# A change to a kernel

A Trainium2 kernel in raw Bass. Each change is traced through the code before it is run; then its result is given, and at the end why.

## The inputs

From the reference program:

~~~python
D_MODEL = 1024
BATCH = 1
SEQ = 1024
DEPTH = 1
N_META = 16
EPS = 1e-6
POOL_WINDOWS = (2, 4, 8, 16)
N_POOL_GROUPS = 4
D_POOL = D_MODEL // 2
POOL_GROUP = D_POOL // N_POOL_GROUPS
N_HEADS = 8
D_LAT = D_MODEL // 8
N_IDX_HEADS = 8
D_IDX = 32
INDEX_SCALE = (N_IDX_HEADS ** -0.5) * (D_IDX ** -0.5)
ATTN_SCALE = D_LAT ** -0.5
Q_BLOCK = 128
TOP_K_MAX = 256
D_CONV = D_MODEL // 2
CONV_WIDTH = 3
N_BRANCH = 3
D_FF = -(-8 * D_MODEL // (3 * 256)) * 256
SPLITS = (D_POOL, N_HEADS * D_LAT, D_LAT, N_IDX_HEADS * D_IDX, D_IDX,
          N_IDX_HEADS, D_CONV, D_CONV, D_CONV, N_BRANCH * D_MODEL)
N_IN = sum(SPLITS)
MEM_LEN = 256
HEAD_DIM = 64
CHUNK = 128
A_GROUPS = 4
A_WIDTH = D_MODEL // 2
A_GROUP_W = A_WIDTH // A_GROUPS
SWA_HEADS = 4
SWA_KV_HEADS = 2
SWA_WIDTH = SWA_HEADS * HEAD_DIM
SWA_KV_WIDTH = SWA_KV_HEADS * HEAD_DIM
WINDOW = 128
MEM_HEADS = 4
MEM_WIDTH = MEM_HEADS * HEAD_DIM
MIX_WIDTH = A_WIDTH + SWA_WIDTH + MEM_WIDTH
N_BUCKETS = 32
NEG = -1e30
def setup_inputs(seed=0):
    out = dict(first_inputs(seed))
    for name, value in second_inputs(seed + 1).items():
        if name != "x":
            out[name + "_2"] = value
    return out
def setup_inputs(seed=0):
    import zlib
    import numpy as np
    out = dict(_drawn_inputs(seed))
    spreads = {}
    factors = {'b_gate': 8.0,
     'kv_norm_g': 3.459,
     'mem_norm_g_2': 8.0,
     'v_norm_g_2': 17.576,
     'v_norm_b_2': 41.808,
     'attn_sinks_2': 129.772,
     'b_spatial_2': 5.51,
     'rel_bias_2': 28.044}
    for name, (base, spread) in spreads.items():
        noise = np.random.default_rng([zlib.crc32(name.encode()), seed]).standard_normal(out[name].shape)
        drawn = base * np.exp(spread * noise) if base else spread * noise
        out[name] = __import__('jax').numpy.asarray(drawn.astype(out[name].dtype))
    for name, factor in factors.items():
        out[name] = (out[name] * factor).astype(out[name].dtype)
    return out
~~~

## The kernel

This version passes the check below. Parts that the changes do not touch are left out, as marked.

~~~python
from contextlib import ExitStack
import numpy as np
import concourse.bass as bass
from concourse import mybir
ALU = mybir.AluOpType
ACT = mybir.ActivationFunctionType
F32 = mybir.dt.float32
F32R = mybir.dt.float32r
P = 128
D = 1024
KD = D // P
S = 1024
META = 16
T = S + META
# ... lines 15 to 22 left out
NB = S // P
# ... lines 24 to 80 left out
def second_plan():
# ... lines 82 to 103 left out
    for k in range(KD):
        panel(("wout", k), 2 * NB if k == KD - 1 else 0)
# ... lines 106 to 120 left out
def build(nc, I, out, scratch):
# ... lines 122 to 165 left out
    with ExitStack() as ctx:
# ... lines 167 to 174 left out
        x_hi = place("x_hi", [P, KD, T], F32R)
        x_lo = place("x_lo", [P, KD, T], F32R)
# ... lines 177 to 180 left out
        SC_AT = [sum(block_keys(a) for a in range(b)) for b in range(NB + 1)]
        score = place("score", [P, SC_AT[NB]], F32)
# ... lines 183 to 193 left out
        w_tok = place("w_tok", [P, NB, 8], F32)
# ... lines 195 to 216 left out
        osum = place("osum", [P, 3, NB], F32)
# ... lines 218 to 278 left out
        def xb(low, prod, k):
# ... lines 280 to 282 left out
            return (x_lo if low else x_hi)[:, m + k, t0:t0 + BANK]
# ... lines 284 to 298 left out
        def sr(low, s):
            k = s % SLOTS
            if s >= 5 * HJ - 1:
                return (x_lo if low else x_hi)[:, k, BANK:S]
            return x_hi[:, k, 0:BANK] if not low else x_lo[:, k, 0:BANK] if k < 4 else x_hi[:, k + 2, 0:BANK]
# ... lines 304 to 309 left out
        RS = 1152 + 2 * KD * T * 4 + 6 * KD * P * 4
# ... lines 311 to 313 left out
        vln_lo = place("vln_lo", [P, NB, BANK], F32R, RA + 16 * S)
        vd_hi = place("vd_hi", [P, NB, 2, P], F32R, RA)
        vd_lo = place("vd_lo", [P, NB, 2, P], F32R, RA + 8 * S)
        kd_hi = place("kd_hi", [P, 2, S], F32R, RA + 16 * S)
        kd_lo = place("kd_lo", [P, 2, S], F32R, RA + 24 * S)
        wy = place("wy", [P, NB, BANK], F32, RA)
        mem_junk = place("mem_junk", [P, 2, D], F32, W_RAW + 16 * S)
        av_s = place("av_s", [P, 4, S], F32, RB)
        vln_hi = place("vln_hi", [P, NB, BANK], F32R, RB + 16 * S)
# ... lines 323 to 326 left out
        x2_tok = place("x2_tok", [P, NB, D], F32, RB)
        yz = place("yz", [P, KD, S], F32, RS)
# ... lines 329 to 359 left out
        ps = ctx.enter_context(nc.psum_tensor("ps", [P, 8, BANK], F32))
# ... lines 361 to 381 left out
        trans_full, pthi_done, ptlo_done, pv_step = sem("trans_full"), sem("pthi_done"), sem("ptlo_done"), sem("pv_step")
# ... lines 383 to 397 left out
        pvg_done = sem("pvg_done")
# ... lines 399 to 405 left out
        SCORES = [(b, k0 + ch * w, w, hg) for b in range(NB) for k0, nch, w in pieces(b) for ch in range(nch) for hg in range(2)]
# ... lines 407 to 415 left out
        GROUPS = [(b, g) for b in range(NB) for g in range(2)]
# ... lines 417 to 458 left out
        mqhi_done, MQHI_0 = qhi_done, NB
# ... lines 460 to 489 left out
        yloa_done, YLOA_0 = mlo_done, 2 * KD
        vlnlo_done, VLNLO_0 = pooled_done, 4
        kdlo_done, KDLO_0 = brlo_done, 12
        ylob_done, YLOB_0 = qlo_done, NB
# ... lines 494 to 516 left out
        UNITS2 = [(b, kind) for b in range(NB) for kind in range(2)]
        def key_chunks(n):
            return [1] if n == 0 else [0, 1]
        TURN_AT = {t: i for i, t in enumerate((n, kc) for n in range(len(UNITS2)) for kc in key_chunks(n))}
# ... lines 521 to 610 left out
        def _(sp):
# ... lines 612 to 779 left out
            for key in PANELS2[6:]:
# ... lines 781 to 785 left out
                if key == ("wout", 2):
                    for n in range(4):
                        sp.wait_ge(x2_store[n], 32)
                    sp.wait_ge(lg_full, LG_0 + len(UNITS2))
# ... lines 790 to 792 left out
                    sp.wait_ge(pv_full, PV_0 + len(UNITS2))
                    sp.dma_start(fg_row[:, :], I["final_g"].partition_broadcast(P)).then_inc(x2_load, 16)
            for b in range(NB):
# ... lines 796 to 801 left out
        def _(pe):
# ... lines 803 to 860 left out
            def first_tile(kind, j, group, between=None):
# ... lines 862 to 865 left out
                for k in range(KD):
                    for i, (w, r) in enumerate(((w_hi, x_hi), (w_hi, x_lo), (w_lo, x_hi))):
# ... lines 868 to 881 left out
            for m in range(2):
                product(("qi", m), x_hi, x_lo, REAL)
# ... lines 884 to 889 left out
            for r in range(NB):
# ... lines 891 to 904 left out
            def scored_product(kind, m, chunks):
# ... lines 906 to 908 left out
                product((kind, m), x_hi, x_lo, chunks, behind=behind)
# ... lines 910 to 929 left out
            for m in range(KD):
                product(("g0", m), x_hi, x_lo, REAL)
# ... lines 932 to 934 left out
            for m in range(4):
                product(("cc", m), x_hi, x_lo, FULL)
                product(("cu", m), x_hi, x_lo, FULL)
                product(("cb", m), x_hi, x_lo, REAL)
            for m in range(KD):
                product(("g2", m), x_hi, x_lo, REAL)
# ... lines 941 to 957 left out
            def dense(i, parts=(0, 1)):
# ... lines 959 to 975 left out
                for k in [k for part in parts for k in range(4 * part, 4 * part + 4)]:
                    for e, (w, r) in enumerate(((w_hi, x_hi), (w_hi, x_lo), (w_lo, x_hi))):
# ... lines 978 to 1029 left out
            for m in range(KD):
                product(("wb1", m), x_hi, x_lo, [(BANK, BANK)])
# ... lines 1032 to 1039 left out
            for h in range(2):
                for m in range(KD):
                    product(("wo%d" % h, m), x_hi, x_lo, [HALF[h]], ready=KD * h if m == 0 else None)
# ... lines 1043 to 1160 left out
            def panel2(key):
                for j, (t0, w) in enumerate(HALF):
                    linear(key, j, x_hi, x_lo, t0, w)
# ... lines 1164 to 1170 left out
            def both_panels(j, t0):
# ... lines 1172 to 1175 left out
                for k in range(KD):
                    pe.wait_ge(nlo_odd if k % 2 else nlo_even, 4 * j + k // 2 + 1)
                    for m in range(2):
                        for i, (wt, r) in enumerate(((w_hi, x_hi), (w_hi, x_lo), (w_lo, x_hi))):
# ... lines 1180 to 1186 left out
            linear(("au", 0), 0, x_hi, x_lo, 0, BANK)
# ... lines 1188 to 1203 left out
            linear(("au", 1), 0, x_hi, x_lo, 0, BANK)
# ... lines 1205 to 1225 left out
            for m in range(4):
                linear(("av", m), 0, x_hi, x_lo, 0, BANK, (lambda: turn_values(2 * m - 1)) if m else None)
                linear(("av", m), 1, x_hi, x_lo, BANK, BANK)
                turn_values(2 * m)
            linear(("au", 2), 0, x_hi, x_lo, 0, BANK, lambda: turn_values(7))
# ... lines 1231 to 1234 left out
            linear(("au", 2), 1, x_hi, x_lo, BANK, BANK)
            spatial(0)
            linear(("au", 3), 0, x_hi, x_lo, 0, BANK)
            spatial(1)
            spatial(2)
            linear(("au", 3), 1, x_hi, x_lo, BANK, BANK)
            spatial(3)
            spatial(4)
            linear(("sk", 0), 0, x_hi, x_lo, 0, BANK)
            spatial(5)
            spatial(6)
            linear(("sk", 0), 1, x_hi, x_lo, BANK, BANK)
            spatial(7)
            panel2(("sv", 0))
            pe.wait_ge(svf_done, SVF_0 + 2)
            for n in range(2):
                b = upper(("svt", n))
                for c in range(4):
                    mm = pe.transpose(ps[:, b, P * c:P * c + P], sv_f[:, BANK * n + P * c:BANK * n + P * c + P], ident[:, :])
                mm.then_inc(up_full, 1)
            for kind in ("sq", "mq"):
                for m in range(2):
                    panel2((kind, m))
            for m in range(4, 8):
                panel2(("z", m))
            pe.wait_ge(sqlo_done, SQLO_0 + 4)
            pe.wait_ge(mqlo_done, MQLO_0 + 4)
            pe.wait_ge(kdlo_done, KDLO_0 + 1)
            pe.wait_ge(mklo_done, MKLO_0 + 2)
            pe.wait_ge(svlo_done, SVLO_0 + 4)
            pe.wait_ge(sp_sum, SPSUM_0 + 8)
            pe.wait_ge(mvtlo_done, MVTLO_0 + 1)
            def logits2(n):
                blk, kind = UNITS2[n]
                if n >= 1:
                    pe.wait_ge(e2_done, E2_0 + 4 * n)
                q_parts, k_parts = ((mq_hi, mq_lo), (mk_hi, mk_lo)) if kind else ((sq_hi, sq_lo), (kd_hi, kd_lo))
                a, z = (0, MEM) if kind else (P * max(blk - 1, 0), P * blk + P)
                for c, (i, (x, y)), u in [(c, e, u) for c in range(2) for e in enumerate(((0, 0), (0, 1), (1, 0))) for u in range(2)]:
                        r0, h = DH * u, 2 * c + u
                        o = 2 * P * c + 2 * P - (z - a)
                        mm = pe.matmul(ps[:, 4 + h % 2, o:o + z - a], q_parts[x][r0:r0 + DH, c, P * blk:P * blk + P],
                                       k_parts[y][r0:r0 + DH, c, a:z], start=i == 0, stop=i == 2)
                mm.then_inc(lg_full, 1)
            def turn2(n):
                pe.wait_ge(pn_done, PN_0 + 4 * n + 4)
                for kc in key_chunks(n):
                    if n >= 1 and (n - 1, kc) in TURN_AT:
                        pe.wait_ge(p2lo_done, P2LO_0 + TURN_AT[n - 1, kc] + 1)
                    for h in range(4):
                        mm = pe.transpose(ps[:, 6 + kc, P * h:P * h + P], p_s[:, n % 2, 2 * (h % 2) + h // 2, P * kc:P * kc + P], ident[:, :])
                    mm.then_inc(pt_full, 1)
            def values2(n):
                blk, kind = UNITS2[n]
                if n >= 1:
                    pe.wait_ge(pvg_done, 2 * n)
                pe.wait_ge(p2lo_done, P2LO_0 + TURN_AT[n, 1] + 1)
                for c in range(2):
                    chunks = key_chunks(n)
                    for kc in chunks:
                        if kind:
                            v_hi, v_lo = mv_hi[:, kc, P * c:P * c + P], mv_lo[:, kc, P * c:P * c + P]
                        else:
                            v_hi, v_lo = vd_hi[:, blk - 1 + kc, c, :], vd_lo[:, blk - 1 + kc, c, :]
                        for i, (a, r) in enumerate(((v_hi, p2_hi), (v_hi, p2_lo), (v_lo, p2_hi))):
                            mm = pe.matmul(ps[:, 3, 2 * P * c:2 * P * c + 2 * P], a, r[:, kc, 2 * P * c:2 * P * c + 2 * P],
                                           start=kc == chunks[0] and i == 0, stop=kc == chunks[-1] and i == 2)
                mm.then_inc(pv_full, 1)
            logits2(0)
            for n in range(len(UNITS2)):
                if n + 1 < len(UNITS2):
                    logits2(n + 1)
                turn2(n)
                linear(("z", n // 4), n % 4, x_hi, x_lo, 2 * P * (n % 4), 2 * P)
                values2(n)
            def out_step(half, k, b):
                hi, lo = out_weights(k)
                for i, (y, w) in enumerate(((x_hi, hi), (x_lo, hi), (x_hi, lo))):
                    mm = pe.matmul(ps[:, b, :], y[:, k, P * b:P * b + P], w[:, half * BANK:half * BANK + BANK],
                                   start=k == 0 and i == 0, stop=k == KD - 1 and i == 2)
                return mm
# ... lines 1316 to 1322 stand in the diff
            for b in range(NB):
                pe.wait_ge(wy_done, WY_0 + b + 1)
                for k in range(KD):
                    mm = out_step(1, k, b)
                mm.then_inc(lin_full, 1)
        @block.scalar
        def _(act):
            def split(p):
                if p >= PB2 + len(PANELS2):
                    return
                act.wait_ge(raw_load[p % 2], 16 * (p // 2 + 1))
                if p >= 2:
                    act.wait_ge(lin_full, through(p - 2))
                act.copy(w_hi[:, p % 2, 0:width(p)], w_raw[:, p % 2, 0:width(p)]).then_inc(whi_done, 1)
            def split_behind(key):
                split(PANEL_AT[key] + 2)
            def tile(key, j):
                act.wait_ge(lin_full, TILE_AT[key, j] + 1)
                return tile_bank(key, j)
            for name, row in VEC.items():
                n = int(np.prod(I[name].shape)) // P
                a = I[name]
                a = a.rearrange("(n p) -> n p", p=P) if len(a.shape) == 1 else (
                    a[0].rearrange("(n p) -> n p", p=P) if len(a.shape) == 2 else a[0].rearrange("t (n p) -> (t n) p", p=P))
                act.dma_start(vec_rows[row:row + n, :], a).then_inc(vec_load, 16)
            act.wait_ge(vec_full, 1)
            act.copy(vec[:, :], ps[:, 7, 0:rows]).then_inc(vec_ready, 1)
            def squared(r):
                k = tile_rows(r)
                act.wait_ge(x_load[r], 32 if r == 0 else 16)
                if r >= 2:
                    act.wait_ge(sq_done, r - 1)
                act.activation(junk[0:k, r % 2, :], x_tok[0:k, r, :], ACT.Square, accum_out=ss[0:k, r:r + 1]).then_inc(sq_done, 1)
            for gi, (t0, tiles, w) in enumerate(XGROUPS):
                for r in tiles:
                    squared(r)
                if gi == 1:
                    for c in range(4):
                        act.wait_ge(xr_full, KD + c + 1)
                        act.copy(xt_f[:, c, BANK:2 * BANK], ps[:, c, :]).then_inc(xr_act, 1)
                k = tile_rows(tiles[0])
                act.wait_ge(inv_done, gi + 1)
                act.activation(rstd[0:k, tiles[0]:tiles[-1] + 1], rstd[0:k, tiles[0]:tiles[-1] + 1], ACT.Sqrt).then_inc(rt_done, 1)
            act.wait_ge(xr_full, 2 * KD + 1)
            act.copy(xt_f[:, :, 2 * BANK:T], ps[:, 3, 0:P].rearrange("p (c t) -> p c t", t=META)).then_inc(xr_act, 1)
            split(0)
            split(1)
            act.wait_ge(vec_ready, 1)
            n = 0
            for t0, tiles, w in XGROUPS:
                for c in range(KD):
                    act.wait_ge(xt_full, n + 1)
                    act.activation(x_hi[:, c, t0:t0 + w], ps[:, 4 + n % 4, 0:w], ACT.Copy, scale=v("norm1_g", c)).then_inc(xhi_done, 1)
                    n += 1
            for j, (t0, w) in enumerate(FULL):
                b = tile(("c", 0), j)
                act.activation(c_sq[:, t0:t0 + w], ps[:, b, 0:w], ACT.Square).then_inc(csq_done, 1)
                act.copy(c_raw[:, t0:t0 + w], ps[:, b, 0:w]).then_inc(craw_done, 1)
            split_behind(("c", 0))
            for j, (t0, w) in enumerate(FULL):
                b = tile(("kw", 0), j)
                real = max(t0, META)
                act.copy(w_row[32:40, real - META:t0 + w - META], ps[32:40, b, real - t0:w])
                act.copy(ki_f[0:32, t0:t0 + w], ps[0:32, b, 0:w]).then_inc(kif_done, 1)
            split_behind(("kw", 0))
            for m in range(2):
                for j, (t0, w) in enumerate(HALF):
                    b = tile(("qi", m), j)
                    act.copy(qi_hi[:, m, t0:t0 + w], ps[:, b, 0:w]).then_inc(qihi_done, 1)
                split_behind(("qi", m))
            act.wait_ge(ki_copies, 48)
            act.copy(ki_hi[:, :], ki_f[:, :]).then_inc(kihi_done, 1)
            b = tile(("wtok", 0), 0)
            act.mul(w_tok[:, :, :], ps[:, b, 0:64].rearrange("p (r h) -> p r h", h=8), IDX_SCALE).then_inc(wtok_done, 1)
            def rectified(kind, m, j, half):
                for n in scores_behind(kind, m, j, half):
                    w = SCORES[n][2]
                    for r in range(4):
                        act.wait_ge(pair_full, n + 1)
                        if n:
# ... lines 1403 to 1533 left out
            for g, (blk, hg) in enumerate(GROUPS):
# ... lines 1535 to 1556 left out
                if hg == 0 and blk + 2 < NB:
# ... lines 1558 to 1771 left out
            def u_tile(m, j):
                t0, w = HALF[j]
                b = tile2(("au", m), j)
                act.activation(yz[:, m, t0:t0 + w], ps[:, b, :], ACT.Gelu_apprx_tanh).then_inc(au_done, 1)
# ... lines 1776 to 1866 left out
            for m in range(4, 8):
                for j, (t0, w) in enumerate(HALF):
                    b = tile2(("z", m), j)
                    act.activation(yz[:, m, t0:t0 + w], ps[:, b, :], ACT.Silu).then_inc(zs_done, 1)
                behind2(("z", m))
            def exps2(n):
                blk, kind = UNITS2[n]
# ... lines 1874 to 1884 left out
            for n in range(len(UNITS2)):
# ... lines 1886 to 1890 left out
                if n + 1 < len(UNITS2):
# ... lines 1892 to 1902 left out
            def y_high(m):
                act.wait_ge(zt_done, min(2 * m + 2, NB))
                if m >= 4:
                    act.wait_ge(pvg_done, 2 * len(UNITS2))
                act.copy(x_hi[:, m, 0:S], yz[:, m, :]).then_inc(yhi_done, 1)
            def out_high(k):
                p = AT2["wout", k]
                act.wait_ge(raw_load[p % 2], 16 * (p // 2 + 1))
                if k < 4:
                    act.wait_ge(lg_full, LG_0 + len(UNITS2))
                else:
                    act.wait_ge(yloa_done, YLOA_0 + (2 if k < 6 else 4))
                    act.wait_ge(ylob_done, YLOB_0 + (2 if k < 6 else 4))
# ... lines 1916 to 1926 left out
            for b in range(NB):
                act.wait_ge(lin_full, TICK2[("wout", KD - 1), b] + 1)
                act.copy(wy[:, b, :], ps[:, b, :]).then_inc(wy_done, 1)
            for b in range(NB):
# ... lines 1931 to 1934 left out
            for b in range(NB):
                act.wait_ge(lin_full, TICK2[("wout", KD - 1), NB + b] + 1)
                if b < 2:
                    act.wait_ge(wysq_done, WYSQ_0 + NB - 1 + b)
# ... lines 1939 to 1944 left out
        def _(dve):
# ... lines 1946 to 1965 left out
            for t0, tiles, w in XGROUPS:
                for c in range(KD):
                    dve.wait_ge(xhi_done, n + 1)
                    dve.scalar_tensor_tensor(out=x_lo[:, c, t0:t0 + w], in0=ps[:, 4 + n % 4, 0:w], scalar=v("norm1_g", c),
# ... lines 1970 to 2081 left out
            def attended(c):
                dve.wait_ge(ofhi_done, OFHI_0 + c + 1)
                dve.tensor_tensor(x_lo[:, c, 0:BANK], o_f[:, c, :], x_hi[:, c, 0:BANK], ALU.subtract).then_inc(oflo_odd, 1)
# ... lines 2085 to 2089 left out
            for g, (blk, hg) in enumerate(GROUPS):
# ... lines 2091 to 2103 left out
                if blk >= 4:
                    dve.wait_ge(ohi_done, g + 1)
                    dve.tensor_tensor(x_lo[:, 4 * hg:4 * hg + 4, P * blk:P * blk + P],
# ... lines 2107 to 2112 left out
            def mixed_low(j, m):
                dve.wait_ge(mhi_done, KD * j + m + 1)
                dve.tensor_tensor(x_lo[:, m, half(j)], mh[j][:, m, :], x_hi[:, m, half(j)], ALU.subtract).then_inc(mlo_done, 1)
# ... lines 2116 to 2275 left out
            def normed_low(q):
                m, (t0, w) = q % KD, HALF[q // KD]
                dve.wait_ge(nhi_done, q + 1)
                dve.tensor_tensor(x_lo[:, m, t0:t0 + w], normed_tile(q), x_hi[:, m, t0:t0 + w], ALU.subtract).then_inc(nlo_odd, 1)
# ... lines 2280 to 2482 left out
            dve.wait_ge(vlnlo_done, VLNLO_0 + NB)
            for n in range(8):
                g, h = n // 2, n % 2
                dve.wait_ge(au_done, AU_0 + AU_FOR[g])
                dve.wait_ge(up_full, UP_0 + UP_AT["sp", n] + 1)
                if n >= 2:
                    dve.wait_ge(sp_done, SP_0 + n - 1)
                t = vn_s[:, n % 2, :].rearrange("p (b t) -> p b t", b=4)
                dve.tensor_tensor(t, ps[:, ub(("sp", n)), :].rearrange("p (b t) -> p b t", b=4),
                                  bsp[:, g, :].unsqueeze(1).broadcast_to([P, 4, P]), ALU.add).then_inc(sp_sum, 1)
                dve.wait_ge(sp_sum, SPSUM_0 + n + 1)
                dve.tensor_tensor(yz[:, g, BANK * h:BANK * h + BANK], yz[:, g, BANK * h:BANK * h + BANK], vn_s[:, n % 2, :], ALU.mult).then_inc(sp_done, 1)
            for n in range(2):
                for u in range(2):
                    dve.wait_ge(svhi_done, SVHI_0 + 2 * n + 2)
                    o = vd_hi[:, 4 * n:4 * n + 4, :, DH * u:DH * u + DH]
                    dve.tensor_tensor(vd_lo[:, 4 * n:4 * n + 4, :, DH * u:DH * u + DH],
                                      ps[:, ub(("svt", n)), :].rearrange("p (b c d) -> p b c d", b=4, c=2), o, ALU.subtract).then_inc(svlo_done, 1)
            for kind, hi, lo, hi_done, before, lo_done in (("sq", sq_hi, sq_lo, sqhi_done, SQHI_0, sqlo_done), ("mq", mq_hi, mq_lo, mqhi_done, MQHI_0, mqlo_done)):
                for m in range(2):
                    for j, (t0, w) in enumerate(HALF):
                        dve.wait_ge(hi_done, before + 2 * m + j + 1)
                        dve.tensor_tensor(lo[:, m, t0:t0 + w], ps[:, lb((kind, m), j), :], hi[:, m, t0:t0 + w], ALU.subtract).then_inc(lo_done, 1)
            dve.wait_ge(bias_done, BIAS_0 + 2)
            dve.wait_ge(sink_done, 1)
            MX = 3 * NB
            def maxima(n):
                blk, kind = UNITS2[n]
                s_ = n % 2
                k0 = P if n == 0 else 0
                first = MX + 4 * (n // 2) + (3 if kind else 0)
                dve.wait_ge(lg_full, LG_0 + n + 1)
                lg = ps[:, 4:6, :].rearrange("p u (c k) -> p (u c) k", c=2)
                if kind:
                    dve.tensor_reduce(mx2[:, s_, :], lg, mybir.AxisListType.X, ALU.max).then_inc(mx_step, 1)
                    dve.wait_ge(mx_step, first + 1)
                    dve.tensor_scalar(nm2[:, s_, :], mx2[:, s_, :], -(DH ** -0.5), None, ALU.mult).then_inc(nm2_done, 1)
                    return
                if n >= 2:
                    dve.wait_ge(pt_full, TURN_AT[n - 2, 1] + 1)
                dve.scalar_tensor_tensor(out=p_s[:, s_, :, k0:2 * P], in0=lg[:, :, k0:2 * P], scalar=DH ** -0.5, in1=bias[:, :, k0:2 * P],
                                         op0=ALU.mult, op1=ALU.add).then_inc(mx_step, 1)
                dve.wait_ge(mx_step, first + 1)
                dve.tensor_reduce(mx2[:, s_, :], p_s[:, s_, :, k0:2 * P], mybir.AxisListType.X, ALU.max).then_inc(mx_step, 1)
                dve.wait_ge(mx_step, first + 2)
                dve.tensor_tensor(mx2[:, s_, :], mx2[:, s_, :], sink[:, :], ALU.max).then_inc(mx_step, 1)
                dve.wait_ge(mx_step, first + 3)
                dve.tensor_tensor(se2[:, s_, :], sink[:, :], mx2[:, s_, :], ALU.subtract).then_inc(mx_step2, 1)
                dve.tensor_scalar(nm2[:, s_, :], mx2[:, s_, :], -1.0, None, ALU.mult).then_inc(nm2_done, 1)
            def normed(n):
                blk, kind = UNITS2[n]
                s_ = n % 2
                k0 = P if n == 0 else 0
                dve.wait_ge(e2_done, E2_0 + 4 * n + 4)
                if not kind:
                    dve.wait_ge(b_done, blk + 1)
                    dve.tensor_tensor(rs2[:, s_, :], rs2[:, s_, :], se2[:, s_, :], ALU.add).then_inc(pn_step, 1)
                    dve.wait_ge(pn_step, 3 * blk + 1)
                dve.reciprocal(rs2[:, s_, :], rs2[:, s_, :]).then_inc(pn_step, 1)
                dve.wait_ge(pn_step, 3 * blk + 2 + kind)
                for h in range(4):
                    dve.tensor_scalar(p_s[:, s_, h, k0:2 * P], p_s[:, s_, h, k0:2 * P], rs2[:, s_, h:h + 1], None, ALU.mult).then_inc(pn_done, 1)
            maxima(0)
            normed(0)
            dve.wait_ge(zs_done, ZS_0 + 8)
            for n, (blk, kind) in enumerate(UNITS2):
                if n + 1 < len(UNITS2):
                    maxima(n + 1)
                for kc in key_chunks(n):
                    t = TURN_AT[n, kc]
                    dve.wait_ge(p2hi_done, P2HI_0 + t + 1)
                    if n >= 1:
                        dve.wait_ge(pv_full, PV_0 + n)
                    dve.tensor_tensor(p2_lo[:, kc, :], ps[:, 6 + kc, :], p2_hi[:, kc, :], ALU.subtract).then_inc(p2lo_done, 1)
                if n + 1 < len(UNITS2):
                    normed(n + 1)
                if n % 2:
                    m, t0 = n // 4, BANK * (n // 2 % 2)
                    dve.wait_ge(zg_done, n // 2 + 1)
                    dve.tensor_tensor(yz[:, m, t0:t0 + BANK], yz[:, m, t0:t0 + BANK], z_s[:, :], ALU.mult).then_inc(zt_done, 1)
                dve.wait_ge(pv_full, PV_0 + n + 1)
                o = ps[:, 3, :].rearrange("p (c u t) -> p c u t", c=2, u=2)
# ... lines 2565 to 2571 stand in the diff
            for b in range(NB):
                dve.wait_ge(ysq_done, YSQ_0 + b + 1)
                dve.wait_ge(wysq_done, WYSQ_0 + b + 1)
                dve.tensor_tensor(osum[:, 2, b:b + 1], osum[:, 0, b:b + 1], osum[:, 1, b:b + 1], ALU.add).then_inc(os_step, 1)
                dve.wait_ge(os_step, 3 * b + 1)
                dve.tensor_scalar(osum[:, 2, b:b + 1], osum[:, 2, b:b + 1], 1.0 / D, EPS, ALU.mult, ALU.add).then_inc(os_step, 1)
                dve.wait_ge(os_step, 3 * b + 2)
                dve.reciprocal(osum[:, 2, b:b + 1], osum[:, 2, b:b + 1]).then_inc(os_step, 1)
                dve.wait_ge(osrt_done, b + 1)
                if b >= 4:
                    dve.wait_ge(o_store[b % 4], 16)
                dve.scalar_tensor_tensor(out=o_s[b % 4][:, 0:BANK], in0=wy[:, b, :], scalar=osum[:, 2, b:b + 1], in1=pg[:, 0:BANK],
                                         op0=ALU.mult, op1=ALU.mult).then_inc(on_done, 1)
                dve.scalar_tensor_tensor(out=o_s[b % 4][:, BANK:D], in0=ps[:, b, :], scalar=osum[:, 2, b:b + 1], in1=pg[:, BANK:D],
                                         op0=ALU.mult, op1=ALU.mult).then_inc(on_done, 1)
                dve.wait_ge(on_done, 2 * b + 2)
                dve.wait_ge(x2g_done, X2G_0 + b + 1)
                dve.tensor_tensor(o_s[b % 4][:, BANK:D], o_s[b % 4][:, BANK:D], x2_tok[:, b, BANK:D], ALU.add).then_inc(oa_done, 1)
        @block.gpsimd
        def _(pool):
            pool.memset(ident[:, :], 0.0).then_inc(const_ready, 1)
            pool.memset(ones[:, :], 1.0).then_inc(const_ready, 1)
            pool.memset(causal[:, :], 0.0).then_inc(const_ready, 1)
            pool.memset(anti[:, :], 0.0).then_inc(rb_const, 1)
            pool.memset(relb[:, :], 0.0).then_inc(rb_const, 1)
            pool.wait_ge(const_ready, 3)
            pool.affine_select(out=ident[:, :], in_=ident[:, :], compare_op=ALU.not_equal, fill=1.0, base=0,
                               pattern=[[-1, P]], channel_multiplier=1).then_inc(const_ready, 1)
            pool.affine_select(out=causal[:, :], in_=causal[:, :], compare_op=ALU.is_ge, fill=FILL, base=0,
                               pattern=[[-1, P]], channel_multiplier=1).then_inc(const_ready, 1)
            pool.wait_ge(rb_const, 2)
            pool.affine_select(out=anti[:, :], in_=anti[:, :], compare_op=ALU.not_equal, fill=1.0, base=1 - P,
                               pattern=[[1, P]], channel_multiplier=1).then_inc(rb_const, 1)
            def split(p):
                if p >= PB2 + len(PANELS2):
                    return
                pool.wait_ge(whi_done, p + 1)
                n = width(p)
                pool.tensor_tensor(w_lo[:, p % 2, 0:n], w_raw[:, p % 2, 0:n], w_hi[:, p % 2, 0:n], ALU.subtract).then_inc(wlo_done, 1)
            def split_behind(key):
                split(PANEL_AT[key] + 2)
            split(0)
            split(1)
            split_behind(("c", 0))
            split_behind(("kw", 0))
            split_behind(("qi", 0))
            split_behind(("qi", 1))
            def sums(g):
                pool.wait_ge(u_done, 3 * (g + 1))
                if g >= 1:
                    pool.wait_ge(pooled_done, g)
                src, shift = u_s[:, g % 2], 1
                for i in range(g + 1):
                    dst, lead = sum_s[:, i % 2], 2 * shift - 1
                    if i:
                        pool.wait_ge(pool_step, SUMS_AT[g] + i)
                    pool.tensor_tensor(dst[:, lead:T], src[:, lead:T], src[:, lead - shift:T - shift], ALU.add).then_inc(pool_step, 1)
                    src, shift = dst, 2 * shift
            def less_itself(g):
                mean = sum_s[:, (g + 1) % 2, 0:S]
                pool.wait_ge(pool_step, SUMS_AT[g] + g + 1)
                pool.tensor_scalar(mean, sum_s[:, g % 2, META:T], 1.0 / 2 ** (g + 1), None, ALU.mult).then_inc(pool_step, 1)
                pool.wait_ge(pool_step, SUMS_AT[g] + g + 2)
                pool.tensor_tensor(mean, mean, u_s[:, g % 2, META:T], ALU.subtract).then_inc(pool_sub, 1)
            def pooled_parts(g):
                mean = sum_s[:, (g + 1) % 2, 0:S]
                if g == 1:
                    pool.wait_ge(cn_done, 1)
                if g == 2:
                    pool.wait_ge(cklo_done, 3)
                    pool.wait_ge(clo_done, 1)
                pool.wait_ge(pool_sub, g + 1)
                pool.tensor_copy(pool_hi[:, g, :], mean).then_inc(pool_step, 1)
                pool.wait_ge(pool_step, SUMS_AT[g] + g + 3)
                pool.tensor_tensor(pool_lo[:, g, :], mean, pool_hi[:, g, :], ALU.subtract).then_inc(pooled_done, 1)
            SUMS_AT = [sum(g + 3 for g in range(n)) for n in range(4)]
            split_behind(("u", 0))
            sums(0)
            less_itself(0)
            split_behind(("u", 1))
# ... lines 2652 to 2717 left out
            def attended(c):
                pool.wait_ge(ofhi_done, OFHI_0 + c + 1)
                pool.tensor_tensor(x_lo[:, c, 0:BANK], o_f[:, c, :], x_hi[:, c, 0:BANK], ALU.subtract).then_inc(oflo_even, 1)
# ... lines 2721 to 2725 left out
            for g, (blk, hg) in enumerate(GROUPS):
# ... lines 2727 to 2735 left out
                if hg == 0 and blk + 2 < NB:
# ... lines 2737 to 2745 left out
            def normed_low(q):
                m, (t0, w) = q % KD, HALF[q // KD]
                pool.wait_ge(nhi_done, q + 1)
                pool.tensor_tensor(x_lo[:, m, t0:t0 + w], normed_tile(q), x_hi[:, m, t0:t0 + w], ALU.subtract).then_inc(nlo_even, 1)
# ... lines 2750 to 2827 left out
                        down_combined(n // 2)
                    if i == 5:
                        pool.wait_ge(sil_done, silu(n, 1))
                        pool.tensor_tensor(a[1][:, :], a[1][:, :], g1[0][:, :], ALU.mult).then_inc(am_done, 1)
                    if i == 6:
                        pool.wait_ge(po_done, po(n, 5))
                        pool.tensor_tensor(a[0][:, :], a[0][:, :], g0[0][:, :], ALU.mult).then_inc(am_done, 1)
            def with_residual(p, pieces):
                for f in pieces:
                    m, h = FINAL[4 * (p - 3) + f]
                    pool.wait_ge(h_load, H_LOAD_0 + 16 * KD)
                    if p == 3:
                        pool.wait_ge(ev_done, f + 1)
                    else:
                        pool.wait_ge(dn_done, (0 if p == 6 else 4) + f + 1)
                    src = {3: d1[:, f, :], 4: d4[f], 5: d4[f], 6: d2[:, f, :]}[p]
                    pool.tensor_tensor(mix[:, m, half(h)], mix[:, m, half(h)], src, ALU.add).then_inc(pre_done, 1)
            def final_sums(z):
                if z in (0, 8):
                    return
                m, h = FINAL[z]
                pool.wait_ge(sq2_done, 2 * z + 2)
                if added(z) > 1:
                    pool.wait_ge(acc2b_done, added(z) - 1)
                pool.tensor_tensor(acc2[1][h][:, :], acc2[1][h][:, :], n_sq2[1][:, z % 2, :], ALU.add).then_inc(acc2b_done, 1)
            for s in range(STEPS):
                p, j = s // HJ, s % HJ
                block_low(M2 + s + SLOTS)
                inner_low(s + SLOTS)
                if p == 2 and j in (2, 3):
                    with_residual(3, (2 * j - 4, 2 * j - 3))
                if p == 2 and 5 <= j < 9:
                    with_residual(6, (j - 5,))
                if p == 3 and 1 <= j < 5:
                    with_residual(4, (j - 1,))
                if s == 3 * HJ + 10:
                    pool.wait_ge(c2_load, 7 * 16)
                    pool.affine_select(out=w_sp[:, :, :], in_=w_sp[:, :, :], compare_op=ALU.is_ge, fill=0.0, base=0,
                                       pattern=[[0, 4], [-1, P]], channel_multiplier=1).then_inc(wsp_done, 1)
                if p == 4 and 2 <= j < 6:
                    final_sums(j - 2)
                if p == 4 and 6 <= j < 10:
                    with_residual(5, (j - 6,))
                if p == 5 and 1 <= j < 5:
                    final_sums(3 + j)
                if p == 6 and j in (3, 5, 7):
                    final_sums(9 + (3, 5, 7).index(j))
                if s - NORMED_AT in (2, 4, 6, 8):
                    normed_low(s - NORMED_AT - 2)
                if s in SPLIT_STEPS:
                    split(AT2[PANELS2[SPLIT_STEPS.index(s)]])
            for q in range(KD, 2 * KD, 2):
                normed_low(q)
            for m in range(2):
                behind2(("au", m))
            for n in range(4):
                pool.wait_ge(x2_store[n], 32)
            def ln_low(n):
                m, h = n // 2, n % 2
                pool.wait_ge(vlnhi_done, VLNHI_0 + n + 1)
                o = (slice(None), slice(4 * h, 4 * h + 4), slice(P * m, P * m + P))
                pool.tensor_tensor(vln_lo[o], vn_s[:, n % 2, :].rearrange("p (b c) -> p b c", b=4), vln_hi[o], ALU.subtract).then_inc(vlnlo_done, 1)
            for m in range(4):
                if m:
                    ln_low(2 * m - 2)
                behind2(("av", m))
                if m:
                    ln_low(2 * m - 1)
            ln_low(6)
            behind2(("au", 2))
            ln_low(7)
            behind2(("au", 3))
            behind2(("sk", 0))
            behind2(("sv", 0))
            for kind in ("sq", "mq"):
                for m in range(2):
                    behind2((kind, m))
            pool.wait_ge(kdhi_done, KDHI_0 + 1)
            pool.tensor_tensor(kd_lo[:, :, :], kd_f[:, :, :], kd_hi[:, :, :], ALU.subtract).then_inc(kdlo_done, 1)
            for m in (4, 5, 6, 7, 0, 1, 2, 3):
# ... lines 2908 to 2918 stand in the diff
            out_low(3)
            y_low(5)
            y_low(7)
            for k in range(4, KD):
                out_low(k)
            for b in range(NB):
                pool.wait_ge(x2_load, 32)
                pool.tensor_tensor(x2_tok[:, b, :], x2_tok[:, b, :], fg_row[:, :], ALU.mult).then_inc(x2g_done, 1)
            for b in range(NB):
                pool.wait_ge(x2g_done, X2G_0 + b + 1)
                pool.wait_ge(on_done, 2 * b + 1)
                pool.tensor_tensor(o_s[b % 4][:, 0:BANK], o_s[b % 4][:, 0:BANK], x2_tok[:, b, 0:BANK], ALU.add).then_inc(ob_done, 1)
_INS = ["x", "meta", "norm1_g", "w_in", "b_gate", "pool_w", "pool_scale", "w_a", "kv_norm_g", "w_b", "conv_w", "w_c", "w_o",
        "norm2_g", "w_gate_up", "w_down", "final_g", "mem_2", "pre_norm_g_2", "post_norm_g_2", "mem_norm_g_2",
        "w_in_2", "w_mem_kv_2", "v_norm_g_2", "v_norm_b_2", "w_spatial_2", "b_spatial_2", "attn_sinks_2", "rel_bias_2", "w_out_2"]
def kernel(**inputs):
    import concourse.bacc as bacc
    from concourse.bass_utils import run_bass_kernel_spmd
    nc = bacc.Bacc("TRN2", target_bir_lowering=False, num_devices=1, dynamic_dma_scratch_size=1024)
    arrays, I = {}, {}
    for name in _INS:
        a = np.ascontiguousarray(inputs[name])
        arrays[f"in_{name}"] = a
        I[name] = nc.dram_tensor(f"in_{name}", a.shape, mybir.dt.from_np(a.dtype), kind="ExternalInput").ap()
    arrays["in_bucket_table"] = bucket_table()
    I["bucket_table"] = nc.dram_tensor("in_bucket_table", (64, SWA_SPAN), F32, kind="ExternalInput").ap()
    out = nc.dram_tensor("out_0", (1, S, D), F32, kind="ExternalOutput").ap()
    scratch = {name: nc.dram_tensor(f"{name}_scratch", (KD, P, S), F32, kind="Internal").ap() for name in ("q", "g1")}
    scratch["h"] = nc.dram_tensor("h_scratch", (KD, P, S), F32, kind="Internal").ap()
    scratch["xt"] = nc.dram_tensor("xt_scratch", (KD, P, T), F32, kind="Internal").ap()
    scratch["as"] = nc.dram_tensor("as_scratch", (7, FC // 2, P, BANK), F32, kind="Internal").ap()
    scratch["wt"] = nc.dram_tensor("wt_scratch", (4, FC // 2, P, BANK), F32, kind="Internal").ap()
    scratch["x2"] = nc.dram_tensor("x2_scratch", (S, D), F32, kind="Internal").ap()
    scratch["rb"] = nc.dram_tensor("rb_scratch", (4, SWA_SPAN), F32, kind="Internal").ap()
    build(nc, I, out, scratch)
    return run_bass_kernel_spmd(nc, [arrays], core_ids=[0]).results[0]["out_0"]
~~~

## The check

Each version is built for the chip and then run in the instruction-level simulator with its race detector on. The run must end, and the outputs must be finite and agree with the reference within bounds. A version can fail by a data race, a semaphore race, a deadlock, NaN or inf, wrong values, a read of memory that it has not written, or a refusal by the build. The simulator fills memory that was never written with NaN and refuses most reads of bytes that still belong to an earlier tile. The race detector takes semaphore waits and drains, with what follows from them, as order. Queue order serves between TensorE's matmuls and transposes, except in the row-tile case below; on another engine it does not order a compute instruction's write after an earlier compute instruction's read, whatever the distance. It also counts as data races, when nothing orders them, two engines on one PSUM bank and 32-partition quadrant, reads included; two matmuls from different row tiles of one tiling mode into one bank and quadrant; and two Pool instructions in which different Q7 cores both read or both write the same 16 partitions, the cores being counted from each operand's start partition. A wait on an engine's compute instruction covers its earlier compute instructions. Most reads of SBUF or PSUM bytes last written under another tensor's name are refused, padding included.

## Change 1, to the kernel above

~~~diff
--- before.py
+++ after.py
@@ -1316,7 +1316,9 @@
             for k in range(KD):
                 pe.wait_ge(wlo_done, AT2["wout", k] + 1)
                 pe.wait_ge(ylob_done if k % 2 else yloa_done, (YLOB_0 if k % 2 else YLOA_0) + k // 2 + 1)
-                for b in range(NB):
+                for b in ((0, 1, 2, 4, 5, 6, 7, 3) if k == 0 else range(NB)):
+                    if k == 0 and b == 3:
+                        pe.wait_ge(pvg_done, 2 * len(UNITS2))
                     mm = out_step(0, k, b)
                     if k == KD - 1:
                         mm.then_inc(lin_full, 1)
@@ -2565,7 +2567,8 @@
                 for u in range(2):
                     y = yz[DH * u:DH * u + DH, 4 + 2 * kind:6 + 2 * kind, P * blk:P * blk + P]
                     dve.tensor_tensor(y, y, o[DH * u:DH * u + DH, :, u, :], ALU.mult).then_inc(pvg_done, 1)
-            for m in range(0, KD, 2):
+            dve.wait_ge(yloa_done, YLOA_0 + 1)
+            for m in range(2, KD, 2):
                 dve.wait_ge(yhi_done, YHI_0 + m + 1)
                 dve.tensor_tensor(x_lo[:, m, 0:S], yz[:, m, :], x_hi[:, m, 0:S], ALU.subtract).then_inc(yloa_done, 1)
             dve.wait_ge(pg_load, 16)
@@ -2908,11 +2911,12 @@
                 behind2(("z", m))
             def y_low(m):
                 pool.wait_ge(yhi_done, YHI_0 + m + 1)
-                pool.tensor_tensor(x_lo[:, m, 0:S], yz[:, m, :], x_hi[:, m, 0:S], ALU.subtract).then_inc(ylob_done, 1)
+                pool.tensor_tensor(x_lo[:, m, 0:S], yz[:, m, :], x_hi[:, m, 0:S], ALU.subtract).then_inc(ylob_done if m else yloa_done, 1)
             def out_low(k):
                 p = AT2["wout", k]
                 pool.wait_ge(whi_done, p + 1)
                 pool.tensor_tensor(out_weights(k)[1], w_raw[:, p % 2, :], out_weights(k)[0], ALU.subtract).then_inc(wlo_done, 1)
+            y_low(0)
             y_low(1)
             out_low(2)
             y_low(3)
~~~

### Trace

1. Hunks in order.
 - PE, out-projection first half: at k=0 the banks go 0,1,2,4,5,6,7,3, and `pvg_done` is waited at 32 before bank 3.
 - DVE: y_low for m=0 is removed, a wait on `yloa_done` at YLOA_0+1 is added, and the loop now runs m=2,4,6.
 - Pool: `y_low` increments `yloa_done` when m is 0, else `ylob_done`. A call `y_low(0)` is added before `y_low(1)`. It touches x_lo row 0, yz row 0 and x_hi row 0.

2. Counts. `yloa_done` is `mlo_done` with YLOA_0=16. Pool adds one (17), then DVE adds three for m=2,4,6 (18,19,20). PE waits at k=0,2,4,6 for 17,18,19,20. `ylob_done` still gets m=1,3,5,7, matching k=1,3,5,7. The act waits at YLOA_0+2 and +4 still mean rows 0,2 and rows 0,2,4,6.

3. Can different increments meet a `yloa_done` wait, now that two engines raise it? DVE executes `dve.wait_ge(yloa_done, YLOA_0 + 1)` before its first increment, so 17 can only be Pool's, and 18 follows it. The sixteen mixed_low increments lie far earlier, upstream of everything that feeds the second layer. The order is total.

4. Pool's new operands: does yz row 0 hold its final data? DVE multiplies with m=n//4, so n=1 and n=3 finish row 0, giving `zt_done` 1 and 2. `y_high(0)` waits min(2,8)=2, copies to x_hi row 0 and raises `yhi_done`. Pool waits YHI_0+1. DVE's writes reach Pool through act, and x_hi is written by the very act instruction waited for. Concurrent DVE writes from `pvg_done` products touch rows 4 to 7 only. All operands are SBUF and legal for Pool, and each spans 128 partitions from 0, so every core keeps its own partitions.

5. Pool's write to x_lo row 0 against PE's reads. The last reader is `linear(("z", n // 4), n % 4, x_hi, x_lo, ...)` at n=15. `y_high` is defined after act's unit loop, so its first call follows that loop. The body that consumes the z tiles is partly left out, but `zg_done` is consumed by DVE in pairs through z_s and the visible z 4..7 tiles are read by act. With the last z tile read by act before `y_high(0)`, that read had waited for PE's tile, so PE's x_lo reads precede `yhi_done`. The same chain already has to protect x_hi row 0 from `y_high(0)`.

6. PE starting early is the real change: formerly 17 came from DVE after its last product. Which PSUM readers might remain when PE enters k=0?
 - Banks 6 and 7: `values2(15)` waits `p2lo_done` at TURN_AT[15,1]+1. DVE's subtraction had waited `p2hi_done`, so both readers are finished.
 - Banks 4 and 5: `turn2(15)` waits `pn_done` at 64 above its base. normed(15) waits `e2_done` at 64 above its base, and maxima(15) is earlier on DVE. Both readers are covered.
 - Banks 0 to 2: z tiles, read by act before `y_high(0)`; act, then Pool, then PE orders them.
 - Bank 3: DVE reads it in the two products of unit 15. `pvg_done` rises twice per unit, 32 over 16 units, which is `2 * len(UNITS2)`. The added wait stands immediately before the first write of bank 3, and that bank comes last at k=0.

7. Accumulation: at k=0 each bank receives start on i=0 exactly once, whichever order. Banks are separate, so the flag clears no other group. At k=1..7 the order returns to 0..7 and `lin_full` is raised only at k=7 in bank order, so act's bank numbering holds.

8. Other waits that leaned on DVE's old y_low(0): `out_high(4)` and later need at least YLOA_0+2, which is DVE's m=2 after all its products. Act's wy writes and the later squares follow `lin_full` at k=7, which needs 20. `out_high(k<4)` waits on `lg_full`, untouched. `y_high(4)` and later wait `pvg_done` themselves.

9. Deadlock? Pool's `y_low(0)` needs YHI_0+1 while the next call `y_low(1)` already needed YHI_0+2, so Pool blocks on nothing new. act's `y_high(0)` needs `zt_done` 2, long past. DVE's new wait sits after its last `pvg_done` increment, so PE's bank 3 wait does not hang on it. The chain act, Pool, DVE, PE has no return edge in the printed lines.

10. Weighing: no fault found. The riskiest new access is PE's first write of bank 3 against DVE's final product; `pe.wait_ge(pvg_done, 2 * len(UNITS2))` closes it. The residual doubt is the unprinted act loop that reads the z tiles. The forecast is that the version passes.

Verdict before the run: it passes the check (chance of passing: 90 in 100).

### Result

The version passed the check. It also gave the right result on a Trainium2 chip.

## Why change 1 passed

A near version failed with a data race:

~~~text
PsumBankConflict: PSUM bank conflict (core 0): PE WRITE(ps) and the earlier DVE READ(ps) both use PSUM bank 3, partitions 0-31, and nothing orders them: the earlier instruction is DVE instruction #2511 and engine PE is only synchronized with DVE instructions through #2509.
Prior Instruction I-21627 : DVE TensorTensor wait:S[pv_step]>=104 out=[dt.float32@yz_197_set+7040:[[8192, 64], [1024, 2], [1, 128]]] in=[dt.float32@yz_197_set+7040:[[8192, 64], [1024, 2], [1, 128]], dt.float32@ps_set+1536:[[4096, 64], [256, 2], [1, 128]]] op=AluOpType.mult  update:S[pvg_done]++1
[cut]
~~~

From that version to this one:

~~~diff
--- before.py
+++ after.py
@@ -1317,5 +1317,7 @@
                 pe.wait_ge(wlo_done, AT2["wout", k] + 1)
                 pe.wait_ge(ylob_done if k % 2 else yloa_done, (YLOB_0 if k % 2 else YLOA_0) + k // 2 + 1)
-                for b in range(NB):
+                for b in ((0, 1, 2, 4, 5, 6, 7, 3) if k == 0 else range(NB)):
+                    if k == 0 and b == 3:
+                        pe.wait_ge(pvg_done, 2 * len(UNITS2))
                     mm = out_step(0, k, b)
                     if k == KD - 1:
~~~

The weak spot is PSUM bank 3. Besides `wlo_done` for its weights, PE's k=0 step waits only for row 0's low half, `YLOA_0 + 1`. That increment now comes from Pool's `y_low(0)`, whose one wait is on `yhi_done`, and the one wait in `y_high(0)` is for `zt_done` 2. None of these covers DVE's last products out of bank 3. In the parent the same increment came from DVE after all its products, which protected the bank.

The near version's message names such a product. Input `ps_set+1536` is 3·512, bank 3 with u=0. Output `+7040` is 6·1024+896, row 6 and block 7, so kind 1, blk 7: unit n=15, its u=0 product. PE was synchronized only through #2509, the product being #2511.

The diff puts bank 3 last at k=0, behind `pe.wait_ge(pvg_done, 2 * len(UNITS2))`. Two increments per unit over 16 units make 32, reached only when both products of unit 15 are complete. The other banks' readers finish before PE arrives. The rule, in the PSUM skill page and in the message, is that two engines must not be on one bank and quadrant at once.

The trace in hindsight. The forecast was right. Step 6 decided it: it singled out bank 3, counted 32 increments over 16 units, and found the wait before the bank's first write. Step 4's `zt_done` trace and step 2's counts 17 to 20 recount correctly. Steps 5 and 6 rested on left-out lines for act's handling of the z tiles and on the z tile banks; the pass settles that doubt for the simulator, and the correct chip result agrees with it. That bank 3 would conflict without the wait is shown by the near version's run.

To carry over. When a semaphore increment moves from one engine to another, list which other accesses the old increment covered, PSUM bank reads included, and find for each what orders it before the next conflicting access; in PSUM that includes another engine's access, read or write, to the same bank and quadrant.
